# A change to a kernel

A Trainium2 kernel in Tile. Each change is traced through the code before it is run; then its result is given, and at the end why.

## The inputs

From the reference program:

~~~python
D_MODEL = 1024
BATCH = 1
SEQ = 512
DEPTH = 1
A_HEADS = 4
A_DK = 128
A_DV = 128
A_CHUNK = 64
A_W = A_HEADS * A_DK
A_V = A_HEADS * A_DV
B_HEADS = 8
B_GROUPS = 2
B_HD = 64
B_Q = B_HEADS * B_HD
B_KV = B_GROUPS * B_HD
CMP_LEN = 32
CMP_STRIDE = 16
CMP_HIDDEN = 256
SEL_LEN = 64
SEL_TOP = 16
N_LOCAL = 2
WINDOW = 512
Q_BLOCK = 128
C_HEADS = 8
C_HD = 64
C_W = C_HEADS * C_HD
C_DECAY_LORA = 64
C_AAA_LORA = 64
C_GATE_LORA = 128
LNX_EPS = 64e-5
REL_BUCKETS = 32
REL_MAX_DIST = 128
D_FF = -(-8 * D_MODEL // (3 * 256)) * 256
N_BRANCH = 3
BRANCH_W = 512
A_SPLITS = (A_W, A_W, A_V, A_V)
B_SPLITS = (B_Q, B_KV, B_KV, B_KV, B_KV, B_KV, B_KV, 3 * B_HEADS)
C_SPLITS = (C_W, C_W, C_W, C_DECAY_LORA, C_AAA_LORA, C_GATE_LORA)
A_IN = sum(A_SPLITS)
B_IN = sum(B_SPLITS)
C_IN = sum(C_SPLITS)
GATE_W = N_BRANCH * D_MODEL
IN_GROUPS = (A_IN, B_IN, C_IN, GATE_W)
N_IN = sum(IN_GROUPS)
kernel_name = "hybrid_hgrn2_nsa_rwkv7_trunk"
_first_inputs = setup_inputs
~~~

The reference program's inputs, by name, type and shape:

~~~text
x: float32 [1, 512, 1024]
c: float32 [1, 1024]
ada_w: float32 [1, 1024, 6144]
ada_b: float32 [1, 6144]
norm1_w: float32 [1, 1024]
norm2_w: float32 [1, 1024]
w_in: float32 [1, 1024, 8216]
hgrn_lb_logits: float32 [1, 512]
hgrn_norm_w: float32 [1, 512]
nsa_pe_k: float32 [1, 32, 64]
nsa_cmp_w1_k: float32 [1, 2048, 256]
nsa_cmp_w2_k: float32 [1, 256, 64]
nsa_pe_v: float32 [1, 32, 64]
nsa_cmp_w1_v: float32 [1, 2048, 256]
nsa_cmp_w2_v: float32 [1, 256, 64]
rel_bias: float32 [32, 8]
rw_mu: float32 [1, 1792]
rw_w0: float32 [1, 512]
rw_w2: float32 [1, 64, 512]
rw_a0: float32 [1, 512]
rw_a2: float32 [1, 64, 512]
rw_g2: float32 [1, 128, 512]
rw_k_k: float32 [1, 512]
rw_k_a: float32 [1, 512]
rw_r_k: float32 [1, 8, 64]
rw_lnx_w: float32 [1, 512]
rw_lnx_b: float32 [1, 512]
w_branch: float32 [1, 3, 512, 1024]
w_out: float32 [1, 1024, 1024]
ffn_w1: float32 [1, 1024, 2816]
ffn_w3: float32 [1, 1024, 2816]
ffn_w2: float32 [1, 2816, 1024]
final_norm_w: float32 [1024]
~~~

## The kernel

This version passes the check below. Parts that the changes do not touch are left out, as marked.

~~~python
from contextlib import ExitStack, nullcontext
import numpy as np
import concourse.bass as bass
import concourse.tile as tile
from concourse import mybir
from concourse._compat import with_exitstack
F32 = mybir.dt.float32
F32R = mybir.dt.float32r
U8 = mybir.dt.uint8
AF = mybir.ActivationFunctionType
ALU = mybir.AluOpType
AX = mybir.AxisListType
PSUM = bass.MemoryType.PSUM
DRAM = bass.MemoryType.DRAM
P = 128
T = 512
D = 1024
# ... lines 18 to 23 left out
TOEP = 640
# ... lines 25 to 27 left out
def _consts():
    s = np.arange(P)
    cols, masks = [], []
    def add(name, a):
        a = np.asarray(a, np.float32)
        CONST_COLS[name] = (sum(c.shape[1] for c in cols), a.shape[1])
        cols.append(a)
    def add_mask(name, a):
        MASK_COLS[name] = (sum(c.shape[1] for c in masks), a.shape[1])
# ... lines 37 to 48 left out
        same = r[:, None] // (2 * L) == c[None, :] // (2 * L)
# ... lines 50 to 62 left out
CONSTS, MASKS = _consts()
# ... lines 64 to 68 left out
for _t, _vs in enumerate(VTILES):
# ... lines 70 to 73 left out
def bc(ap, pos, n):
    a = [list(x) for x in ap.ap]
    a.insert(pos, [0, n])
    return bass.AP(tensor=ap.tensor, offset=ap.offset, ap=a)
FIRST = {k: 1 for k in range(KT)}
class Clock:
    def __init__(self):
        self.at = dict.fromkeys(("PE", "DVE", "ACT", "POOL", "SP"), 0.0)
        self.wrote, self.read, self.slots, self.seen, self.by = {}, {}, {}, {}, {}
        self.bus, self.func, self.last, self.held = 0.0, None, 0.0, 0.0
    def reset(self):
        self.at = dict.fromkeys(self.at, 0.0)
        self.wrote, self.read, self.bus = {}, {}, 0.0
    def keys(self, ap):
        t = ap.tensor
        n = t.name
        if n not in self.slots:
            tag, meta = getattr(t, "tag", None), getattr(t, "tag_meta", None)
            if meta is None:
# ... lines 93 to 98 left out
        hi = lo + sum((c - 1) * x for x, c in dims[1:])
# ... lines 100 to 115 left out
    def count(self, e, op, a, kw):
        aps = [x for x in (*a, *kw.values()) if isinstance(x, bass.AP)]
        outs = aps[:1] + [kw[x] for x in ("accum_out",) if x in kw] + ([a[7]] if op == "tensor_tensor_reduce" else [])
        ins = [x for x in aps if not any(x is o for o in outs)] + ([aps[0]] if op == "copy_predicated" else [])
        t = self.start(e, outs, ins)
        n = max(int(np.prod(x.shape[1:])) for x in aps)
        if "dma" in op:
            self.at[e] = t + {"SP": 0.1, "POOL": 0.55, "ACT": 0.1}[e]
            run = min(4 * (x.ap[-1][1] if x.ap[-1][0] == 1 else 1) for x in aps)
            size = min(int(np.prod(x.shape)) for x in aps) * 4 * min(4.0, max(1.0, 512 / run))
# ... lines 126 to 129 left out
        elif e == "ACT":
# ... lines 131 to 133 left out
            if f not in (None, self.func):
                d += 1.28 if self.func is not None else 0.0
# ... lines 136 to 139 left out
        self.at[e] = t + d
        self.end(outs, ins, t + d)
class Engine:
    def __init__(self, clock, real, name):
        self.clock, self.real, self.name = clock, real, name
    def __getattr__(self, op):
        f = getattr(self.real, op)
        def call(*a, **kw):
            r = f(*a, **kw)
            self.clock.count(self.name, op, a, kw)
            return r
        return call
class Core:
    def __init__(self, clock, nc):
        self.real, self.tensor = nc, nc.tensor
        self.vector, self.scalar, self.gpsimd, self.sync = (Engine(clock, getattr(nc, x), e) for x, e in (
            ("vector", "DVE"), ("scalar", "ACT"), ("gpsimd", "POOL"), ("sync", "SP")))
    def __getattr__(self, x):
        return getattr(self.real, x)
class Order:
    def __init__(self):
        self.clock = Clock()
        self.chains, self.tiles, self.done, self.steps = [], [], {}, []
        self.narrow, self.kind = 0.0, None
        self.rings = {x: [] for x in "gfmn"}
        self.tile = None
    @property
    def at(self):
        return self.clock.at["PE"]
    @at.setter
    def at(self, t):
        self.clock.at["PE"] = t
    def spend(self, o, l, r, turn=False):
        k, m = l.shape[0], int(np.prod(l.shape[1:]))
        n = 128 if turn else int(np.prod(r.shape[1:]))
        kind = (64 if k <= 64 else 128, 128 if turn or m > 64 else 64)
        if turn:
            c = 0.11
        elif l.dtype == F32R:
            c = n / 2400 + 0.0133
        elif kind == (128, 128):
            c = 2 * max(0.11, n / 1200 + 0.02)
        else:
            c = 2 * max(0.028 * kind[0] / 64, n / 2400 * (2 if m > 64 else 1) + 0.005)
        if kind != self.kind:
            c += 0.095
        self.kind = kind
        clock = self.clock
        t = max([clock.at["PE"]] + [clock.ready(x) + 0.07 for x in (l, r)] +
                [max(clock.read.get(x, 0.0), 0.0 if clock.by.get(x) else clock.wrote.get(x, 0.0)) + 0.07 for x in clock.keys(o)])
        if t > clock.at["PE"]:
            self.stall(t - clock.at["PE"], o, l, r)
        clock.at["PE"] = t + c
        clock.end([o], [l, r], t + c, 0.12)
    def stall(self, t, *aps):
        pass
    def chain(self, name, gen, rank, ring="m"):
        self.chains.append([name, gen, (self.at,), rank, ring])
        self.chains.sort(key=lambda c: c[3])
    def job(self, *tiles):
        self.tiles += tiles
    def mark(self, name, *aps):
        self.done[name] = max([self.at] + [self.clock.ready(x) for x in aps])
    def advance(self, c):
        t, kind = self.at, self.kind
        self.clock.last = t
        try:
            w = next(c[1])
        except StopIteration:
            self.chains.remove(c)
            self.done[c[0]] = self.clock.last
            return
        w = w if isinstance(w, tuple) else (w,)
        c[2] = tuple(self.clock.last + x if isinstance(x, (int, float)) else x for x in w)
        self.narrow = max(self.narrow, -2.0) + self.at - t
    def when(self, x):
        if isinstance(x, str):
            return self.clock.at["DVE"] - 0.1 if x == "dve" else self.room(x[1:]) if x[0] == ":" else self.done.get(x, 1e9)
        return self.clock.ready(x) if isinstance(x, bass.AP) else x
    def room(self, ring):
        r = self.rings[ring]
        return self.clock.free(r[-2]) if len(r) > 1 else 0.0
    def ready(self, c):
# ... lines 223 to 236 stand in the diff
            return 0.0
        if not self.tiles:
            return 1e9
        w = self.tiles[0]
        t = max([self.done.get(x, 1e9) for x in w.needs] + [0.0])
        if w.w is None:
            return max(t, w.next(self.clock), self.at + 0.02)
        return max(t, w.ready(self.clock), self.room(w.ring) if w.ring else 0.0)
    def product(self):
        if not self.steps:
            self.tile = self.tiles.pop(0)
            self.steps = self.tile.steps()
# ... lines 249 to 255 stand in the diff
            if side:
                self.advance(side[0])
                continue
            ready = [(self.ready(c), c) for c in self.chains]
            turn = [c for r, c in ready if r <= self.at]
            job = self.job_ready()
            if turn and (self.narrow < pace or job > self.at):
                self.advance(turn[0])
            elif job <= self.at:
                self.product()
            else:
                t = min([r for r, _ in ready] + [job])
                assert t < 1e8, ([(c[0], c[2]) for c in self.chains], [t.needs for t in self.tiles][:3], sorted(self.done))
                self.idle(t)
    def idle(self, t):
        self.narrow = min(self.narrow, 0.0)
        self.at = t
class Weights:
    def __init__(self, load, split, steps, needs=(), ring="g"):
        self.load, self.split, self.todo, self.needs, self.ring = load, split, steps, needs, ring
        self.raw = self.w = self.hi = None
    def prepare(self, clock, split):
        if self.raw is None:
            self.raw = self.load()
        if split and self.w is None:
            if self.split is None:
                self.w = self.raw
            elif self.hi is None:
                if clock.ready(self.raw) <= clock.at["PE"] + 0.2:
                    self.hi = self.split(self.raw, None)
            elif clock.ready(self.hi) <= clock.at["PE"] + 0.2:
                self.w = self.split(self.raw, self.hi)
    def next(self, clock):
        return clock.ready(self.raw if self.hi is None else self.hi) - 0.2
    def ready(self, clock):
        return max(clock.ready(x) for x in (self.w if isinstance(self.w, tuple) else (self.w,)))
    def steps(self):
        return self.todo(self.w)
class Trunk:
    def __init__(self, ctx, tc, ins, out, dbg=None):
        self.ctx, self.tc, self.i, self.out = ctx, tc, ins, out
        self.dbg = dbg or {}
        self.order = Order()
        self.nc = Core(self.order.clock, tc.nc)
        self.uid = 0
    def name(self, s):
        self.uid += 1
        return f"{s}_{self.uid}"
    def t(self, pool, shape, tag, dt=F32, **kw):
        return pool.tile(shape, dt, tag=tag, name=self.name(tag), **kw)
    def psum(self, tag):
        ps = self.t(self.ps, [P, 512], tag, bufs=2)
        self.order.rings[tag].append(ps)
        return ps
    def load(self, dst, src):
        self.nc.sync.dma_start(dst, src)
    def psg(self):
        return self.psum("g")
    def psf(self):
        return self.psum("f")
    def psm(self):
        return self.psum("m")
    def psn(self):
        return self.psum("n")
    def cst(self, name):
        a, n = CONST_COLS[name]
        return self.consts[:, a - P:a - P + n]
    def msk(self, name):
        a, n = MASK_COLS[name]
        return self.masks[:, a:a + n]
    def vec(self, name, j, n=1):
        t, r0, _ = VROWS[name]
        return self.vT[t][:, r0 + j:r0 + j + n]
    def dump(self, name, ap):
        if name in self.dbg:
            self.nc.sync.dma_start(self.dbg[name], ap)
    def mm(self, o, l, r, **kw):
        self.order.spend(o, l, r)
        return self.nc.tensor.matmul(o, l, r, **kw)
    def tr(self, o, x, ident):
        self.order.spend(o, x, x, True)
        return self.nc.tensor.transpose(o, x, ident)
    def split_w(self, src, nk, n, dst=None):
        nc = self.nc
        raw = self.t(self.wp, [P, 1024], "wraw", bufs=3)
        rv = raw[:, :nk * n].rearrange("p (k n) -> p k n", k=nk)
        self.load(rv, src.rearrange("(k p) n -> p k n", p=P))
        hi, lo = dst or (self.t(self.wp, [P, 1024], "whi", F32R, bufs=2), self.t(self.wp, [P, 1024], "wlo", F32R, bufs=2))
        f = nk * n
        nc.scalar.copy(hi[:, :f], raw[:, :f])
        nc.vector.tensor_tensor(lo[:, :f], raw[:, :f], hi[:, :f].bitcast(F32), op=ALU.subtract)
        return (hi[:, :f].rearrange("p (k n) -> p k n", k=nk), lo[:, :f].rearrange("p (k n) -> p k n", k=nk))
    def mm3(self, ps, l, r, first, last):
        mm = self.mm
        mm(ps, l[0], r[0], start=first, stop=False)
        mm(ps, l[0], r[1], start=False, stop=False)
        mm(ps, l[1], r[0], start=False, stop=last)
    def gemm_t(self, ps, w, h, nk):
        for k in range(nk):
            self.mm3(ps, (w[0][:, k], w[1][:, k]), (h[0][:, k], h[1][:, k]), k == 0, k == nk - 1)
    def setup(self):
        nc, tc, ctx, i = self.nc, self.tc, self.ctx, self.i
        self.cp = ctx.enter_context(tc.tile_pool(name="cp", bufs=1))
        self.hp = ctx.enter_context(tc.tile_pool(name="hp", bufs=1))
        self.wp = ctx.enter_context(tc.tile_pool(name="wp", bufs=2))
        self.ps = ctx.enter_context(tc.tile_pool(name="ps", bufs=4, space=PSUM))
        self.dr = ctx.enter_context(tc.tile_pool(name="dr", bufs=1, space=DRAM))
    def load_vecs(self, t, pool):
        nc, i = self.nc, self.i
        rows = self.t(pool, [sum(n for _, n in VTILES[t]), P], f"vrows{t}")
        for name, _ in VTILES[t]:
            ap = i[name]
            if name == "rw_r_k":
                ap = ap.rearrange("l (q two) d -> (l q) (two d)", two=2)
            else:
                ap = ap.rearrange("l (q p) -> (l q) p", p=P)
            _, r0, n = VROWS[name]
            nc.sync.dma_start(rows[r0:r0 + n], ap)
        return rows
    def turn_vecs(self, rows):
        nc = self.nc
        n = rows.shape[0]
        ps = self.psn()
        nc.tensor.transpose(ps[:, :n], rows, self.ident[:n, :n])
        vT = self.t(self.cp, [P, n], f"vT{len(self.vT)}")
        nc.vector.tensor_copy(vT, ps[:, :n])
        self.vT.append(vT)
        if len(self.vT) == 2:
            mn = VROWS["rw_mu"][2]
            self.omu = self.t(self.cp, [P, mn], "omu")
            nc.vector.tensor_scalar(self.omu, self.vec("rw_mu", 0, mn), -1.0, 1.0, op0=ALU.mult, op1=ALU.add)
    def setup_vecs(self):
        nc = self.nc
        self.cond = self.t(self.cp, [P, 8], "cond")
        nc.scalar.activation(self.cond, self.cT, AF.Sigmoid)
        nc.vector.tensor_tensor(self.cond, self.cond, self.cT, op=ALU.mult)
        self.adaT = self.t(self.cp, [P, 48], "adaT")
        self.mhalf = self.t(self.cp, [P, 8], "mhalf")
        nc.gpsimd.memset(self.mhalf, -0.5)
        self.ones = self.t(self.cp, [P, 1], "ones")
        nc.gpsimd.memset(self.ones, 1.0)
    def ada_sum(self, acc, k, w):
        V = self.nc.vector
        if k == 0:
            V.tensor_scalar(acc, w, self.cond[:, k:k + 1], None, op0=ALU.mult)
        else:
            V.scalar_tensor_tensor(acc, w, self.cond[:, k:k + 1], acc, op0=ALU.mult, op1=ALU.add)
    def ada_cols(self, ps, blocks, c0, step):
        nc, n = self.nc, len(blocks)
        for q in range(n):
            self.mm(ps[:, q:q + 1], blocks[q], self.ones, start=True, stop=True)
        e = (n - 1) * step + 1
        nc.vector.tensor_tensor(self.adaT[:, c0:c0 + e:step], ps[:, :n], self.vec("ada_b", c0, e)[:, ::step], op=ALU.add)
    def ada_steps(self):
        nc, pool = self.nc, self.pc
        self.ada_row = self.t(self.dr, [12, 512], "adarow")
        blocks = (6, 7, 8, 9, 4, 5, 10, 11)
        todo = [(b, k) for b in blocks for k in range(KT)]
        ahead = []
        def load(b, k):
            w = self.t(pool, [P, 512], "adaw", bufs=2)
            nc.sync.dma_start(w, self.i["ada_w"][0, k * P:(k + 1) * P, b * 512:(b + 1) * 512])
            ahead.append((b, k, w))
        load(*todo.pop(0))
        load(*todo.pop(0))
        while ahead:
            yield ahead[0][2], "dve"
            b, k, w = ahead.pop(0)
            if k == 0:
                acc = self.t(pool, [P, 512], "adacc")
            self.ada_sum(acc, k, w)
            if k < KT - 1:
                yield acc
# ... lines 429 to 443 stand in the diff
            if todo:
                load(*todo.pop(0))
    def gate_row(self, b, dst):
        self.nc.sync.dma_start(dst, self.ada_row[b:b + 1].to_broadcast([P, 512]))
    def first_gemm(self, xs, pool):
        nc, V = self.nc, self.nc.vector
        h = self.h
        s1 = self.t(self.cp, [P, 8], "s1")
        offs = (1536, 1664, 512, 640, 0, 1024)
        pss = [self.psm(), self.psm(), self.psg(), self.psf(), self.psg(), self.psf()]
        pa, px = self.psn(), self.psn()
        def ada(k):
            if k not in self.first_a:
                return
            aw, n = self.first_a[k]
            acc = self.t(pool, [P, 2, 2, P], "facc", bufs=2)[:, :, :n]
            for kk in range(KT):
                self.ada_sum(acc, kk, aw[:, :, kk])
            for x in range(n):
                self.ada_cols(pa[:, 2 * (k + x):2 * (k + x) + 2], [acc[:, 0, x], acc[:, 1, x]], k + x, 8)
            V.scalar_tensor_tensor(s1[:, k:k + n], self.adaT[:, 8 + k:8 + k + n], 1.0, self.vec("norm1_w", k, n), op0=ALU.add, op1=ALU.mult)
        def products(ks):
            w = []
            for k in ks:
                raw = self.first_w[k]
                whi = self.t(self.wp, [P, 1024], "whi", F32R, bufs=2)
                wlo = self.t(self.wp, [P, 1024], "wlo", F32R, bufs=2)
                nc.scalar.copy(whi[:, :768], raw[:, :768])
                V.tensor_tensor(wlo[:, :768], raw[:, :768], whi[:, :768].bitcast(F32), op=ALU.subtract)
                w.append((whi, wlo))
            for q in range(6):
                qs = slice(q * P, (q + 1) * P)
                for k, (whi, wlo) in zip(ks, w):
                    self.mm3(pss[q], (whi[:, qs], wlo[:, qs]), (h[0][:, k], h[1][:, k]), k == 0, k == KT - 1)
        ada(0)
        ada(1)
        self.modulate(xs, 0, px, h, s1[:, 0:1], self.adaT[:, 0:1], pool)
        for k in range(KT):
            if k + 2 < KT:
                ada(k + 2)
            if k + 1 < KT:
                self.modulate(xs, k + 1, px, h, s1[:, k + 1:k + 2], self.adaT[:, k + 1:k + 2], pool)
            if k != KT - 2:
                products((k,) if k < KT - 1 else (k - 1, k))
        return h, dict(zip(offs, pss))
    def first_load(self, k, pool, ada):
        nc = self.nc
        if ada:
            n = FIRST[k]
            m = max(FIRST.values())
            aw = self.t(pool, [P, 2, KT, m * P], "aw", bufs=6 // m)[:, :, :, :n * P]
            for a in range(2):
                nc.sync.dma_start(aw[:, a], self.i["ada_w"][0, :, a * 1024 + k * P:a * 1024 + (k + n) * P].rearrange("(k p) n -> p k n", p=P))
            self.first_a[k] = aw, n
            return
        raw = self.first_w[k] = self.t(pool, [P, 768], "fw", bufs=8)
        rows = self.i["w_in"][0, k * P:(k + 1) * P, C_OFF:C_OFF + 1792]
        nc.sync.dma_start(raw[:, 0:256], rows[:, 1536:1792])
        nc.sync.dma_start(raw[:, 256:512], rows[:, 512:768])
        nc.sync.dma_start(raw[:, 512:768].rearrange("p (a n) -> p a n", a=2), rows.rearrange("p (a n) -> p a n", n=256)[:, 0:5:4, 0:128])
    def rstd(self, dst, ss, scale, eps):
        n = ss.shape[1]
        self.nc.vector.tensor_scalar(dst, ss, scale, eps, op0=ALU.mult, op1=ALU.add)
        self.nc.gpsimd.tensor_tensor(dst, dst, self.mhalf[:, :n], op=ALU.pow)
    def normed(self, dst, x, r):
        self.nc.vector.tensor_scalar(dst[:, :512], x[:, :512], r, None, op0=ALU.mult)
        self.nc.scalar.mul(dst[:, 512:], x[:, 512:], r)
    def norm_x(self, xs, pool):
        nc = self.nc
        ss = self.t(self.cp, [P, 4], "ss")
        rs = self.t(self.cp, [P, 4], "rs")
        for j in range(4):
            junk = self.h[0][:, 2 * j:2 * j + 2].rearrange("p k t -> p (k t)")
            nc.scalar.activation(junk, xs[j], AF.Square, accum_out=ss[:, j:j + 1])
            self.rstd(rs[:, j:j + 1], ss[:, j:j + 1], 1.0 / D, 1e-6)
            self.normed(xs[j], xs[j], rs[:, j:j + 1])
    def modulate(self, xs, k, ps, h, s1, sh, pool, dve=False):
        nc = self.nc
        for j in range(4):
            nc.tensor.transpose(ps[:, j * P:(j + 1) * P], xs[j][:, k * P:(k + 1) * P], self.ident)
# ... lines 524 to 532 left out
    def load_w(self, src, nk, n):
        raw = self.t(self.wp, [P, 1024], "wraw", bufs=3)
        rv = raw[:, :nk * n].rearrange("p (k n) -> p k n", k=nk)
# ... lines 536 to 539 left out
        return raw
    def cut_w(self, raw, hi, nk, n):
        nc, f = self.nc, nk * n
        if hi is None:
            hi = self.t(self.wp, [P, 1024], "whi", F32R, bufs=2)
            nc.scalar.copy(hi[:, :f], raw[:, :f])
            return hi
        lo = self.t(self.wp, [P, 1024], "wlo", F32R, bufs=2)
        nc.vector.tensor_tensor(lo[:, :f], raw[:, :f], hi[:, :f].bitcast(F32), op=ALU.subtract)
        return tuple(x[:, :f].rearrange("p (k n) -> p k n", k=nk) for x in (hi, lo))
    def full(self, src, h, end, needs=()):
        st = []
        def steps(w):
# ... lines 553 to 559 left out
        return Weights(lambda: self.load_w(src, KT, P), lambda raw, hi: self.cut_w(raw, hi, KT, P), steps, needs)
    def proj(self, off, h, tag, n=128):
        ps = self.psum(tag)
# ... lines 563 to 565 left out
    def c_setup(self, first):
        nc = self.nc
        self.ck = {}
        lora = self.lora = self.c_shift(first.pop(1536), 12, "lora")
        nc.scalar.activation(lora[:64], lora[:64], AF.Tanh)
        xg = self.xg = self.c_shift(first.pop(1664), 13, "xg")
        nc.scalar.activation(xg, xg, AF.Sigmoid)
        for off, j, tag, bufs in ((512, 4, "k", 2), (0, 0, "r", 1), (1024, 8, "v", 2), (640, 5, "k", 2)):
            self.ck[off] = self.c_shift(first.pop(off), j, tag, bufs)
    def c_shift(self, ps, j, tag, bufs=1):
        nc = self.nc
        o = self.t(self.pc, [P, T], tag, bufs=bufs)
        nc.scalar.activation(o, ps, AF.Identity, scale=self.omu[:, j:j + 1])
        nc.vector.scalar_tensor_tensor(o[:, 1:], ps[:, :T - 1], self.vec("rw_mu", j), o[:, 1:], op0=ALU.mult, op1=ALU.add)
        return o
    def c_tile(self, nm, p, h, needs=()):
        off, j, bufs = {"r": (0, 0, 1), "k": (512, 4, 2), "v": (1024, 8, 2)}[nm]
        def end(ps):
            self.ck[off + 128 * p] = self.c_shift(ps, j + p, nm, bufs)
            self.order.mark(f"{nm}{p}", self.ck[off + 128 * p])
        return self.full(self.i["w_in"][0, :, C_OFF + off + 128 * p:C_OFF + off + 128 * p + 128], h, end, needs)
    def c_tools(self, pool):
# ... lines 588 to 599 left out
        def each(f):
            ps = self.psm()
# ... lines 602 to 616 left out
        def maps(f):
            for odd in range(2):
                ps = self.psm()
# ... lines 620 to 623 left out
        def turned(src, with_=None):
            ps = self.psm()
            for c in range(4):
                z = src[:, 2 * c:2 * c + 2].rearrange("p a b -> p (a b)")
                if with_ is None:
# ... lines 629 to 649 left out
    def c_pre(self, p):
        nc, pool, mm, done = self.nc, self.pc, self.mm, self.order.done
# ... lines 652 to 662 left out
        pss = [self.psm(), self.psm()]
# ... lines 664 to 682 left out
        k = self.ck.pop(512 + 128 * p)
# ... lines 684 to 695 left out
        r = self.ck.pop(128 * p)
# ... lines 697 to 707 left out
        done[f"g{p}"] = self.order.at
        NB = self.c_blocks(N)
        yield f"v{p}"
        v = s["v"] = self.ck.pop(1024 + 128 * p)
        psb = self.psm()
# ... lines 713 to 715 left out
        done[f"b{p}"] = self.order.at
        self.order.chain(f"P{p}", self.c_subst(NB, s), 1, None)
# ... lines 718 to 724 left out
    def c_pair(self, p, y):
        nc, pool, mm, done = self.nc, self.pc, self.mm, self.order.done
# ... lines 727 to 745 left out
        done[f"G{p}"] = self.order.at
# ... lines 747 to 765 left out
        for q in range(2):
            ps = self.psm()
# ... lines 768 to 775 left out
        for odd, ps in maps(lambda o, h, s: mm(o, PQ[h, s, 0:64], bs[h, s], start=True, stop=True)):
# ... lines 777 to 781 left out
        for odd, ps in maps(zd):
            V.tensor_tensor(by(ZD)[:, :, odd], ps, bc(wend[:, odd::2], 2, 64), op=ALU.mult)
        yield "now"
        for odd, ps in maps(lambda o, h, s: mm(o, PQ[h, s, 0:64], GB[h, s, 1], start=True, stop=True)):
# ... lines 786 to 792 left out
        for c in range(1, 7):
            ps = self.psm()
# ... lines 795 to 805 left out
        for odd, ps in maps(out):
            V.tensor_tensor(by(c64(Y))[:, :, odd], by(c64(Y))[:, :, odd], ps, op=ALU.add)
        self.order.chain(f"T{p}", self.c_tail(p, x, Y, s["bon"], g2), 0.2)
        yield "now"
    def c_tail(self, p, x, Y, bon, g2):
# ... lines 811 to 820 left out
        ps = self.psm()
        self.mm(ps, g2, self.xg, start=True, stop=True)
        V.tensor_tensor(Y, Y, ps, op=ALU.mult)
# ... lines 824 to 856 left out
    def split_act(self, hi, lo, src, scale=1.0):
        self.nc.scalar.mul(hi, src, scale)
        self.nc.vector.scalar_tensor_tensor(lo, src, scale, hi.bitcast(F32), op0=ALU.mult, op1=ALU.subtract)
# ... lines 860 to 871 left out
    def a_pair_tiles(self, off, h, nm, func, name, needs=()):
        st = []
        def steps(kh):
            def of(w):
                def step(j, kk):
# ... lines 877 to 880 left out
                    if kh == 1 and j % 2 == 1 and kk == 3:
# ... lines 882 to 885 left out
                        if j == 3:
                            self.order.mark(name, self.a_[nm])
# ... lines 888 to 890 left out
        return [Weights(lambda kh=kh: self.load_w(src[kh], 4, 256), lambda raw, hi: self.cut_w(raw, hi, 4, 256), steps(kh), needs, "f" if kh == 0 else None) for kh in range(2)]
    def a_tile(self, nm, hd, h, needs=()):
        nc, pool = self.nc, self.pa
        def end(ps):
# ... lines 895 to 903 left out
            self.order.mark(f"{nm}A{hd}", self.a_[nm], *([self.a_["K"]] if nm == "f" else []))
        off = A_OFF + (0 if nm == "q" else 512) + 128 * hd
        return self.full(self.i["w_in"][0, :, off:off + 128], h, end, needs)
    def a_mixer(self, y):
        nc, pool, done = self.nc, self.pa, self.order.done
        V = nc.vector
        mm, tr = self.mm, self.tr
        for hd in range(4):
# ... lines 912 to 922 left out
            done[f"qd{hd}"] = self.order.at
# ... lines 924 to 956 left out
            done[f"fd{hd}"] = self.order.at
# ... lines 958 to 980 left out
            done[f"A{hd}"] = self.order.at
            yield "now"
    def b_bias(self, pool):
# ... lines 984 to 989 left out
        row = self.t(self.wp, [P, 1024], "wraw", bufs=3)[:8, :TOEP]
        for c0, n in ((0, 512), (512, TOEP - 512)):
            ps = self.psn()
            nc.tensor.matmul(ps[:8, :n], rb, oh[:, c0:c0 + n], start=True, stop=True)
            nc.vector.tensor_copy(row[:, c0:c0 + n], ps[:8, :n])
        d = self.t(self.dr, [8, TOEP], "toep8")
        nc.sync.dma_start(d, row)
        return d
    def b_later(self, row):
        yield 40.0
        self.b_spread(row)
    def b_spread(self, row):
        self.toep = self.t(self.dr, [P, 8, TOEP], "toep")
        for hd in range(8):
            self.nc.sync.dma_start(self.toep[:, hd], row[hd:hd + 1].to_broadcast([P, TOEP]))
    def b_tiles(self, h):
# ... lines 1006 to 1008 left out
        def key(nm, off):
            def end(ps):
                kT[nm] = self.t(pool, [P, T], "b" + nm)
                nc.scalar.copy(kT[nm], ps)
                self.order.mark("b" + nm, kT[nm])
# ... lines 1014 to 1019 left out
        gt = self.t(pool, [P, 4, 24], "bgt")
        st = []
        def value(kq):
            rows = w_in[kq * 256:(kq + 1) * 256]
            src = [rows[:, B_OFF + 896:B_OFF + 1024], rows[:, B_OFF + 1152:B_OFF + 1304]]
            def steps(w):
                def step(j):
# ... lines 1027 to 1032 left out
                    if kq == 3:
                        nc.scalar.copy(vg[:, j, :256], st[j][:, :256])
                        nc.scalar.activation(gt[:, j], st[j][:, 256:280], AF.Sigmoid)
                return [lambda j=j: step(j) for j in range(4)]
            return Weights(lambda: self.load_w(src, 2, 280), lambda raw, hi: self.cut_w(raw, hi, 2, 280), steps, (), None)
        self.bproj = qT, kT, vg, gt
        return {**{nm: key(nm, off) for nm, off in (("kc", 512), ("vc", 640), ("ks", 768), ("kw", 1024))},
                "q": [query(i) for i in range(4)], "v": [value(kq) for kq in range(4)]}
    def b_prep(self, proj):
        nc, pool = self.nc, self.pb
        V = nc.vector
        qT, kT, vg, gt = proj
# ... lines 1045 to 1075 left out
    def b_mixer(self, proj, y):
# ... lines 1077 to 1079 left out
        qT, kT, vg, gt = proj
        hf = [slice(0, 64), slice(64, 128)]
        W, KS, kcT, vc4, Q = self.bheld
        for i in (0, 1, 2, 3):
# ... lines 1084 to 1107 left out
            V.tensor_tensor(sm, sm, gt[:, i].rearrange("p (h b) -> p h b", b=3)[:, :, 0], op=ALU.mult)
# ... lines 1109 to 1115 left out
            for b in (1, 2):
                for a0 in (0, 2):
                    PT = [self.t(pool, [P, 4, 2, P], "bpt", bufs=5) for e in range(2)]
                    for a in (a0, a0 + 1):
                        for e in range(2):
                            hd = e * 4 + a
                            pss = self.psm()
# ... lines 1123 to 1129 left out
                            V.tensor_tensor(st[:, 1:2], st[:, 1:2], gt[:, i, hd * 3 + b:hd * 3 + b + 1], op=ALU.mult)
# ... lines 1131 to 1138 left out
                    order = [(e, s) for s in range(nb) for e in (1, 0)]
                    head = product(*order[0])
                    with tc.issue_after(head.ins):
                        for e, s in order[1:]:
# ... lines 1143 to 1149 left out
    def b_compress(self):
# ... lines 1151 to 1154 left out
        for n, nm in enumerate(("nsa_pe_k", "nsa_pe_v")):
            nc.sync.dma_start(per[16 * n:16 * n + 16], self.i[nm][0].rearrange("(j two) d -> j (two d)", two=2))
        yield per
        ps = self.psn()
# ... lines 1159 to 1165 left out
        for n, (nm, _, w2n) in enumerate(kinds):
# ... lines 1167 to 1182 left out
        yield tuple(x for b in blks for x in b)
        self.order.done["blk"] = self.order.at
# ... lines 1185 to 1194 left out
        ps = self.psn()
# ... lines 1196 to 1200 left out
        ps = self.psn()
# ... lines 1202 to 1213 left out
        ps = self.psn()
# ... lines 1215 to 1220 left out
    def b_compress_tiles(self):
        self.bblk, self.bhid = [], []
        def tile(jq):
            def load():
                w1 = self.t(self.wp, [P, 1024], "wraw", bufs=3).rearrange("p (n j c) -> p n j c", n=2, j=2)
                for n, nm in enumerate(("nsa_cmp_w1_k", "nsa_cmp_w1_v")):
                    self.nc.sync.dma_start(w1[:, n], self.i[nm][0, 2 * jq * P:(2 * jq + 2) * P].rearrange("(j p) c -> p j c", p=P))
                return w1
            def step(w1):
                if jq == 0:
                    self.bhid.append(self.psf())
                for j in (2 * jq, 2 * jq + 1):
                    for n in range(2):
                        self.mm(self.bhid[0][64 * n:64 * n + 62, :256], self.bblk[n][j // 8][:, j % 8].rearrange("p g n -> p (g n)"), w1[:, n, j % 2],
                                start=(j == 0), stop=(j == 15), tile_position=(0, 64 * n))
                if jq == 7:
                    self.order.mark("hid", self.bhid[0])
            return Weights(load, None, lambda w1: [lambda: step(w1)], ("blk",), "f" if jq == 0 else None)
        return [tile(jq) for jq in range(8)]
    def gate(self, b, m, h, dst):
        ps = self.proj(G_OFF + 1024 * b + 128 * m, h, "f")
# ... lines 1242 to 1245 left out
    def gate_tiles(self, b, h):
        def tile(m):
            off = G_OFF + 1024 * b + 128 * m
            def end(ps):
                self.nc.scalar.activation(self.merged[:, m], ps, AF.Sigmoid)
            return self.full(self.i["w_in"][0, :, off:off + 128], h, end, ("pm",))
        return [tile(m) for m in range(8)]
    def merge(self, b, y, h, blocks=False):
# ... lines 1254 to 1257 left out
        for m in range(8):
# ... lines 1259 to 1262 left out
            raw = self.t(self.wp, [P, 1024], "wraw", bufs=3)
            hi = self.t(self.wp, [P, 1024], "whi", F32R, bufs=2)
            lo = self.t(self.wp, [P, 1024], "wlo", F32R, bufs=2)
            rv = raw[:, :512].rearrange("p (k n) -> p k n", k=4)
            if b == 1:
                for g in range(2):
                    nc.sync.dma_start(rv[64 * g:64 * g + 64], src[256 * g:256 * g + 256].rearrange("(k d) n -> d k n", d=64))
            else:
                nc.sync.dma_start(rv, src.rearrange("(k p) n -> p k n", p=P))
            nc.scalar.copy(hi[:, :512], raw[:, :512])
            V.tensor_tensor(lo[:, :512], raw[:, :512], hi[:, :512].bitcast(F32), op=ALU.subtract)
            ps = self.psf()
            self.gemm_t(ps, (hi[:, :512].rearrange("p (k n) -> p k n", k=4), lo[:, :512].rearrange("p (k n) -> p k n", k=4)), y, 4)
            if b == 0:
                V.tensor_tensor(merged[:, m], ps, merged[:, m], op=ALU.mult)
            else:
                sg = sgs[m]
                V.scalar_tensor_tensor(sg, sg, 1.0, ps, op0=ALU.add, op1=ALU.mult)
                nc.gpsimd.tensor_tensor(merged[:, m], merged[:, m], sg, op=ALU.add)
            yield
    def run(self):
        nc, tc, ctx, i = self.nc, self.tc, self.ctx, self.i
        V = nc.vector
        self.setup()
        mid = ExitStack()
        with tc.using_default_side("right"):
            self.yp = mid.enter_context(tc.tile_pool(name="yp", bufs=1))
            self.pbr = mid.enter_context(tc.tile_pool(name="pbr", bufs=1, reuse_waits="tile"))
        pcs, pas = ExitStack(), ExitStack()
        self.cc = pcs.enter_context(tc.tile_pool(name="cc", bufs=1))
        with tc.tile_pool(name="p0", bufs=1) as p0:
            self.cT = self.t(self.cp, [P, 8], "cT")
            nc.sync.dma_start(self.cT, i["c"].rearrange("l (q p) -> p (l q)", p=P))
            xs = []
            self.first_a, self.first_w = {}, {}
            self.first_load(0, p0, True)
            self.first_load(1, p0, True)
            for j in range(4):
                x = self.t(p0, [P, D], "x", bufs=4)
                nc.sync.dma_start(x, i["x"][0, j * P:(j + 1) * P])
                xs.append(x)
            self.ident = self.t(self.cp, [P, P], "ident")
            nc.sync.dma_start(self.ident, i["consts"][:, :P])
            self.vT = []
            vrows = [self.load_vecs(0, p0), None]
            self.first_load(0, p0, False)
            for k in range(1, KT):
                if k > 1 and k in FIRST:
                    self.first_load(k, p0, True)
                self.first_load(k, p0, False)
            vrows[1] = self.load_vecs(1, p0)
            self.consts = self.t(self.cc, [P, CONSTS.shape[1] - P], "consts")
            nc.sync.dma_start(self.consts, i["consts"][:, P:])
            raw = self.t(p0, [P, MASKS.shape[1]], "masks0")
            nc.sync.dma_start(raw, i["masks"])
            self.masks = self.t(self.cc, [P, MASKS.shape[1]], "masks", U8)
            nc.gpsimd.tensor_copy(self.masks, raw)
            self.setup_vecs()
            self.h = self.new_h()
            self.norm_x(xs, p0)
            self.turn_vecs(vrows[0])
            h, first = self.first_gemm(xs, p0)
            self.turn_vecs(vrows[1])
            row = self.b_bias(p0)
        self.pc = pcs.enter_context(tc.tile_pool(name="pc", bufs=1))
        with tc.using_default_side("right"):
            self.pa = pas.enter_context(tc.tile_pool(name="pa", bufs=1))
        yc, ya = self.new_y(), self.new_y()
        order = self.order
        self.cp_, self.a_ = {}, {}
        with tc.manual_schedule():
            order.clock.reset()
            self.c_setup(first)
            order.done.update({x: order.clock.at["DVE"] for x in ("now", "k0", "r0", "v0", "k1")})
            order.chain("C", self.c_main(yc), 0)
            order.chain("pre", self.c_pres(), 0.3)
            order.chain("A", self.a_mixer(ya), 0.5, "n")
            order.chain("D", self.ada_steps(), 5, None)
            order.chain("spread", self.b_later(row), 6, None)
            bt = self.b_tiles(h)
            av = lambda n, *x: self.a_pair_tiles(A_OFF + 1024 + 256 * n, h, "av", AF.Identity, f"av{n}", x)
            sg = lambda n, *x: self.a_pair_tiles(A_OFF + 1536 + 256 * n, h, "asg", AF.Sigmoid, f"sg{n}", x)
            af = lambda nm, hd, *x: self.a_tile(nm, hd, h, x)
            cr = lambda nm, p, *x: self.c_tile(nm, p, h, x)
            order.job(af("q", 0), af("f", 0), *av(0), cr("r", 1, "b0"), cr("v", 1), *sg(0), af("q", 1, "qd0"), af("f", 1, "fd0"),
# ... lines 1348 to 1353 stand in the diff
            pks = ExitStack()
            with tc.using_default_side("right"):
                self.pm = pas.enter_context(tc.tile_pool(name="pm", bufs=1, reuse_waits="tile"))
# ... lines 1357 to 1365 stand in the diff
        pcs.close()
        self.yq = ctx.enter_context(tc.tile_pool(name="yq", bufs=1, reuse_waits="tile"))
        with tc.tile_pool(name="pb", bufs=1, reuse_waits="tile") as self.pb:
            yb = self.new_y()
            prep = self.b_prep(self.bproj)
            for _ in self.merge(0, ya, h):
                next(prep, None)
            for _ in prep:
                pass
            with tc.high_priority():
                self.b_mixer(self.bproj, yb)
            self.dump("yb", yb)
        with tc.tile_pool(name="wo", bufs=1, reuse_waits="tile") as wo:
            for _ in self.merge(2, yc, h):
                pass
            whi = [self.t(wo, [P, D], f"wohi{k}", F32R) for k in range(KT)]
            wlo = [self.t(wo, [P, D], f"wolo{k}", F32R) for k in range(KT)]
            for m, _ in enumerate(self.merge(1, yb, h, True)):
                for k in range(max(0, m - 2), m - 1 if m < 7 else KT):
                    raw = self.t(self.wp, [P, D], "wraw", bufs=3)
                    self.load(raw, i["w_out"][0, k * P:(k + 1) * P])
                    self.split_act(whi[k], wlo[k], raw)
            self.dump("merged", self.merged)
            mhi = self.t(self.pbr, [P, 4, T], "bq", F32R), self.t(self.yp, [P, 4, T], "y", F32R, bufs=2)
            mhi = [mhi[k // 4][:, k % 4] for k in range(KT)]
            mlo = self.t(self.yp, [P, 4, T], "y", F32R, bufs=2)
            mlo = [self.t(self.pbr, [P, T], "b" + nm, F32R) for nm in ("kc", "vc", "ks", "kw")] + [mlo[:, k] for k in range(4)]
            for k in range(KT):
                self.split_act(mhi[k], mlo[k], self.merged[:, k])
            gt = []
            for q in range(2):
                gt.append(self.t(self.pm, [P, T], "msg", bufs=2))
                self.gate_row(4 + q, gt[q])
            x2t = self.t(self.yq, [P, 2, D], "yhi"), self.t(self.yq, [P, 2, D], "ylo")
            x2 = [x2t[j // 2][:, j % 2] for j in range(4)]
            xn = [self.merged[:, 2 * j:2 * j + 2].rearrange("p a t -> p (a t)") for j in range(4)]
            ss = self.t(self.cp, [P, 4, 2], "ss2")
            rs = self.t(self.cp, [P, 4], "rs")
            for j in range(4):
                tj = slice(j * P, (j + 1) * P)
                nc.sync.dma_start(x2[j], i["x"][0, tj])
                for q in range(2):
                    cq = slice(q * 512, (q + 1) * 512)
                    ps = self.psg() if q else self.psf()
                    for k in range(KT):
                        self.mm3(ps, (mhi[k][:, tj], mlo[k][:, tj]), (whi[k][:, cq], wlo[k][:, cq]), k == 0, k == KT - 1)
                    tmp = self.t(wo, [P, 512], "wtmp")
                    V.tensor_tensor(tmp, ps, gt[q], op=ALU.mult)
                    V.tensor_tensor(x2[j][:, cq], x2[j][:, cq], tmp, op=ALU.add)
                    nc.scalar.activation(tmp, x2[j][:, cq], AF.Square, accum_out=ss[:, j, q:q + 1])
                    if q == 0:
                        V.tensor_scalar(rs[:, j:j + 1], ss[:, j, 0:1], 1.0 / D, 1e-6, op0=ALU.mult, op1=ALU.add)
                V.tensor_scalar(rs[:, j:j + 1], ss[:, j, 1:2], 1.0 / D, rs[:, j:j + 1], op0=ALU.mult, op1=ALU.add)
                nc.gpsimd.tensor_tensor(rs[:, j:j + 1], rs[:, j:j + 1], self.mhalf[:, 0:1], op=ALU.pow)
                self.dump(f"x2_{j}", x2[j])
                self.normed(xn[j], x2[j], rs[:, j:j + 1])
                if j == 0:
                    nc.scalar.activation(self.t(wo, [P, 1], "wsig"), rs[:, 0:1], AF.Sigmoid)
        with tc.tile_pool(name="p2", bufs=1, reuse_waits="tile") as p2:
            h2 = self.new_h()
            s1 = self.t(self.cp, [P, 8], "s1")
            V.scalar_tensor_tensor(s1, self.adaT[:, 32:40], 1.0, self.vec("norm2_w", 0, 8), op0=ALU.add, op1=ALU.mult)
            for k in range(KT):
                self.modulate(xn, k, self.psn() if k % 2 else self.psm(), h2, s1[:, k:k + 1], self.adaT[:, 24 + k:25 + k], p2, k % 2 == 1)
        pas.close()
        mid.close()
        with tc.tile_pool(name="p3", bufs=1, reuse_waits="tile") as p3:
            ghi, glo = [], []
            for j in range(NFF):
                ghi.append(self.t(p3, [P, T], f"ghi{j}", F32R))
                glo.append(self.t(p3, [P, T], f"glo{j}", F32R))
            for j in range(NFF):
                js = slice(j * P, (j + 1) * P)
                p1, p3_ = (self.psm(), self.psn()) if j % 2 else (self.psg(), self.psf())
                w1, w3 = (self.split_w(i[nm][0, :, js], KT, P, [self.t(p3, [P, 1024], f"w{nm}{x}", F32R) for x in range(2)] if j == 1 else None)
                          for nm in ("ffn_w1", "ffn_w3"))
                with tc.high_priority() if j == 0 else nullcontext():
                    self.gemm_t(p1, w1, h2, KT)
                self.gemm_t(p3_, w3, h2, KT)
                sg = self.t(p3, [P, T], "fsg", bufs=2)
# ... lines 1446 to 1449 left out
            gt = self.t(p3, [P, D], "gt2")
            for q in range(2):
                self.gate_row(10 + q, gt[:, q * 512:(q + 1) * 512])
# ... lines 1453 to 1456 left out
            def close(j, c, nb, ps):
                tmp = self.t(p3, [P, 512], "ftmp", bufs=2)[:, :c.stop - c.start]
                V.tensor_tensor(tmp, ps, gt[:, c], op=ALU.mult)
# ... lines 1460 to 1485 left out
            pss = [self.psm(), self.psm(), self.psn(), self.psn()]
# ... lines 1487 to 1508 left out
def trunk_kernel(ctx: ExitStack, tc: tile.TileContext, ins, out, dbg=None):
    Trunk(ctx, tc, ins, out, dbg).run()
# ... lines 1511 to 1529 left out
~~~

## The check

Each version is built for the chip and then run in the instruction-level simulator with its race detector on. The run must end, and the outputs must be finite and agree with the reference within bounds. A version can fail by a data race, a semaphore race, a deadlock, NaN or inf, wrong values, a read of memory that it has not written, or a refusal by the build. The simulator fills memory that was never written with NaN and refuses most reads of bytes that still belong to an earlier tile. Tile gives a tile its slot at its first write; tiles of one tag take their slots in the order in which the code first writes them, while other ready work may be reordered; a deadlock over slots is found when the kernel is built.

## Change 1, to the kernel above

~~~diff
--- before.py
+++ after.py
@@ -223,14 +223,20 @@
         t = max(map(self.when, c[2]))
         return max(t, self.room(c[4])) if c[4] else t
     def tend(self):
-        loaded = sum(w.raw is not None and w.w is None for w in self.tiles)
+        loaded = sum(w.raw is not None and (w.w is None or w.split is None) for w in self.tiles)
+        loaded += bool(self.steps and self.tile.split is None)
         for x, w in enumerate(self.tiles[:4]):
             if w.raw is None:
                 if loaded >= 3:
                     break
                 w.prepare(self.clock, 0)
                 loaded += 1
-        if self.tiles:
+        for x, w in enumerate(self.tiles[:3]):
+            if all(n in self.done for n in w.needs):
+                if x and self.tiles[0].hi is None:
+                    self.tiles.insert(0, self.tiles.pop(x))
+                break
+        if self.tiles and all(n in self.done for n in self.tiles[0].needs):
             self.tiles[0].prepare(self.clock, 1)
     def job_ready(self):
         if self.steps:
@@ -249,7 +255,7 @@
         t = self.at
         self.steps.pop(0)()
         self.narrow -= 0.8 * (self.at - t)
-    def run(self, until=None, pace=1.5):
+    def run(self, until=None, pace=4):
         while until not in self.done and (self.chains or self.tiles or self.steps):
             self.tend()
             side = [c for c in self.chains if not c[4] and self.ready(c) <= self.at]
@@ -429,15 +435,15 @@
                 if todo:
                     load(*todo.pop(0))
                 continue
-            yield acc, ":m"
-            ps = self.psm()
             if 6 <= b < 10:
-                self.ada_cols(ps, [acc[:, q * P:(q + 1) * P] for q in range(4)], 4 * b, 1)
+                yield acc, ":m"
+                self.ada_cols(self.psm(), [acc[:, q * P:(q + 1) * P] for q in range(4)], 4 * b, 1)
             else:
                 row = self.t(pool, [1, 512], "adaw", bufs=2)
                 nc.sync.dma_start(row, self.i["ada_b"][:, b * 512:(b + 1) * 512])
+                yield acc, row, ":m"
+                ps = self.psm()
                 self.mm(ps[:1], self.ones, acc, start=True, stop=True)
-                yield row, ps
                 nc.vector.tensor_tensor(row, row, ps[:1], op=ALU.add)
                 yield row
                 nc.sync.dma_start(self.ada_row[b:b + 1], row)
@@ -1348,6 +1354,8 @@
                       cr("k", 2, "g0"), bt["kc"], bt["vc"], af("q", 2, "qd1"), cr("r", 2, "b1"), cr("v", 2, "G0"), af("f", 2, "fd1"),
                       *av(1, "A1"), *sg(1, "A1"), bt["ks"], af("q", 3, "qd2"), bt["kw"], cr("k", 3, "g1"), af("f", 3, "fd2"),
                       cr("r", 3, "b2"), cr("v", 3, "G1"), *bt["q"], *bt["v"])
+            kt, gt = self.b_compress_tiles(), self.gate_tiles(0, h)
+            order.job(*gt[:2], *[x for n in range(4) for x in (kt[2 * n], kt[2 * n + 1], gt[2 + n])], *gt[6:])
             order.run("A")
             self.dump("ya", ya)
             pas.close()
@@ -1357,9 +1365,7 @@
                 self.pk = pks.enter_context(tc.tile_pool(name="pk", bufs=1, reuse_waits="tile"))
             self.merged = self.t(self.pm, [P, KT, T], "merged")
             order.done["pm"] = order.at
-            kt, gt = self.b_compress_tiles(), self.gate_tiles(0, h)
             order.chain("K", self.b_compress(), 4, "n")
-            order.job(*gt[:4], *[x for n in range(4) for x in (kt[2 * n], kt[2 * n + 1], gt[4 + n])])
             order.run()
         self.dump("yc", yc)
         pks.close()
~~~

### Trace

1. The diff, hunk by hunk.
- Hunk 1, `tend`: `loaded` also counts loaded tiles with `split is None` and the running unsplit tile. One of the first three tiles may move to the front, and the split waits for `needs`. Touches tags "wraw" (3 slots), "whi" and "wlo" (2 each), and the job order.
- Hunk 2: `pace` goes from 1.5 to 4. Touches the interleaving of chains and jobs.
- Hunk 3, `ada_steps`: in the row branch `psm()` is taken after `yield acc, row, ":m"`, and the yield between matmul and add goes. Touches PSUM tag "m" and tag "adaw".
- Hunks 4 and 5: `kt` and `gt` tiles are created and queued before `order.run("A")`, with 2 leading gate tiles instead of 4. Touches `merged`, PSUM tags "f" and "g", and "wraw".

2. Hunks 4 and 5: are names used before they exist? `b_compress_tiles` only sets `self.bblk, self.bhid = [], []` and builds closures. `gate_tiles` names `self.merged` inside `end`, which needs "pm". `order.done["pm"]` is set after `self.merged = ...`. Loads use `self.wp`, open from `setup`. `job_ready` takes `self.done.get(x, 1e9)` over `needs`, so neither kind of tile runs early.

3. Is every tile queued once? `gt[:2]`, then n=0 gives kt0, kt1, gt2, and n=3 gives kt6, kt7, gt5, then `gt[6:]`. That is gt0..gt7 and kt0..kt7, each once.

4. Can `run("A")` trip `assert t < 1e8`? If gt0 heads the queue, `job` is 1e9. Chain A needs only tiles queued earlier, so either it or the chain it waits on has a finite time, and the loop leaves once "A" is in `done`.

5. When does a tile move forward? The loop stops at the first of three tiles with its needs met. It moves if `x` is nonzero and `tiles[0].hi is None`. A head with unmet needs is no longer split, so its `hi` is None and the move happens. With nothing moved, the head is split only if its needs are met, so "whi" and "wlo" are written in the order of use.

6. Which tiles with met needs can pass, and do they reuse a tag?
- `cr("v", 1)` has no needs and sits behind `cr("r", 1, "b0")`. Tag "v" has `bufs` 2: v0 from `c_setup` and v1 fit together.
- `sg(0)`, `bt["kc"]`, `bt["vc"]`, `bt["ks"]`, `bt["kw"]`, `bt["q"]` and `bt["v"]` have no needs. Keys use their own tags "b"+nm.
- `af("q", 2, "qd1")`: "qd1" follows q1, so q tiles keep their order; f tiles likewise through "fd".
- `cr("r", 2, "b1")` needs `c_pre(1)`, which pops r1, so r1 comes first.
- `cr("v", 2, "G0")` can pass r2, and its need still frees a "v" slot. `cr("k", 3, "g1")` follows k2 or passes it only with g1 done. At g1 both k0 and k1 have been read up to the `done[f"g{p}"]` line, so two slots serve.

7. Do multi-tile accumulations stay in order and adjacent? The `av` and `sg` pairs share needs, so kh=0 precedes kh=1. Once kh=0 runs, kh=1 is head with needs met, and the loop breaks at x=0. value(0..3) have no needs, so they keep their order too. A blocked tile therefore cannot slip between kh=0 and kh=1 while the "f" banks are held. kt tiles all need "blk", so jq runs 0..7 in order.

8. Gate tiles passing kt0. In the second `run`, after gt1 the queue is kt0, kt1, gt2. Without "blk", gt2 is at x=2 and moves forward. Then the window is kt0, kt1, kt2, none ready, and jobs wait for chain K. `bhid` is one `psf()` tile held from jq=0 to jq=7. Gate tiles use the default `ring="g"`, though the steps of `full` are left out. The `start=(j == 0)` matmuls for n=0 and n=1 write partitions 0..61 and 64..125. The Trainium skill, "PSUM — Partial Sum Buffer", says groups in different quadrants of a bank are independent. That code is unchanged.

9. Can "wraw" be asked for a fourth slot? A slot is live from load until the `lo` cut, or until the step for unsplit tiles. The new count covers both cases, and a load is issued only when `loaded < 3`.
- A move frees slots out of load order: with A, B, C loaded and B moved, B is cut first and D loads while A still holds its slot.
- With a free pool, D takes B's slot, whose readers are already written in the code.
- Were slots strictly rotated, D would wait on A's cut, written later on ACT and DVE, and SP would block. Tile allocates from a free pool, so D gets B's slot; only first writes of the tag are ordered.

10. Can a moved tile have `raw is None`, so that `prepare(self.clock, 1)` loads uncounted? Loads go in queue order, so loaded tiles form a prefix. If the tile at x≤2 is unloaded, at most x tiles ahead hold slots, plus a running unsplit tile.
- Three held with the tile at x=2 unloaded needs two blocked tiles and a running kt tile. A kt tile has a single step, written in the same `product` call that pops it, so none is running when `tend` counts.
- A head that is unloaded while a kt tile runs would need `loaded` of 3 with no loaded tile queued, but the count is then 1.
- In step 8's case, kt0 and kt1 hold two slots and gt2 takes the third. The limit is 3.

11. `b_compress` may allocate "wraw" in lines left out; that cannot be checked. kt0 and kt1 may now sit loaded earlier, but their readers are the kt matmuls, which depend on chain K only through `bblk`.

12. Pools across `pas.close()`. Tiles still queued after "A" that write `pa`: all `av`, `sg` and `af` tiles feed chain A's last head, so they finish first. Moves only advance ready tiles, and `pm` and `pk` open after the close.

13. Hunk 3. At k=7, `acc` has been summed from `w`, and `ahead` holds one tile of the next block.
- "adaw" has 2 slots: the next block's `w` and `row`, which takes the slot of the consumed `w`.
- `row` is loaded from `ada_b`, then `ps[:1]` is written with `start=True` and added straight after, so the "m" tile is held over no yield.
- The next `load` follows the store of `row` to `ada_row`.
- Operands are unchanged: DVE reads one PSUM input. `gate_row` reads rows 4, 5, 10, 11, all written.

14. Hunk 2. A larger `pace` lets chains advance further before a product. Data needs go through named yields such as `yield f"v{p}"`, and Tile adds the semaphores, so only emission order changes. Chains holding "m" tiles across yields are partly left out; `room` is a time estimate and the ring logic is unchanged.

15. Weighing. No fault is certain from the printed lines. The riskiest access is the "wraw" load after a moved tile, closed by the `loaded >= 3` break with the widened count. A slot deadlock from the new interleaving, through lines left out, is possible and would show at build. The forecast is a pass.

Verdict before the run: it passes the check (chance of passing: 66 in 100).

### Result

The version passed the check.

## Why change 1 passed

A near version deadlocked:

~~~text
DeadlockException: Deadlock detected!
Tile wraw_853_4924 (needed by I-4925, InstDMACopy from kernel.py::148) is waiting for a slot of tag 'wraw' of pool 'wp' (bufs=3); all of that tag's slots are held by wraw_835_4818, wraw_844_4893, wraw_851_4917.
If the tiles on a line above must be live at the same time, raise bufs= for their tag or give some of them another tag.
  line 1531, in kernel: with tile.TileContext(nc, schedule_with_timeline_sim=True) as tc:
~~~

From that version to this one:

~~~diff
--- before.py
+++ after.py
@@ -224,5 +224,6 @@
         return max(t, self.room(c[4])) if c[4] else t
     def tend(self):
-        loaded = sum(w.raw is not None and w.w is None for w in self.tiles)
+        loaded = sum(w.raw is not None and (w.w is None or w.split is None) for w in self.tiles)
+        loaded += bool(self.steps and self.tile.split is None)
         for x, w in enumerate(self.tiles[:4]):
             if w.raw is None:
~~~

The easiest place to break is the count of live "wraw" tiles. The tag has `bufs=3`, and `tend` issues a load only while `loaded < 3`. The tiles of `b_compress_tiles` pass `None` as `split`, so `prepare` sets `self.w = self.raw`, and their matmuls read the raw tile itself. Its slot stays live until `step(w1)` is written.

The near version counts `w.raw is not None and w.w is None`. An unsplit tile leaves that count once it is prepared at the head, while its slot is still held. One more load can then be issued, four live tiles in all. The message matches: wraw_853_4924 waits while wraw_835_4818, wraw_844_4893 and wraw_851_4917 hold all 3 slots. It does not name the jobs; one holder is likely a kt tile. Its step was likely written behind other work that waited on a DMA held up by the blocked load.

The passing version adds `or w.split is None`, so a prepared unsplit tile counts while queued, and `bool(self.steps and self.tile.split is None)` would cover one whose steps are pending. The tiles of `b_compress_tiles` have a single step, written in the same `product` call that pops them, so in the printed code only the first term changes the count. The rule comes from the code and the message: at most 3 live tiles of the tag. The old count also stands in the original kernel. There the head never changed place and likely the order of emission let the slot free in time; not run in isolation.

The trace in hindsight. Steps 9 and 10 decided it: a slot lives until the `lo` cut or the unsplit step, and the widened count holds loads to 3. The near run shows the old count deadlocks with this job order.

Step 12 is false in "all `av`, `sg` and `af` tiles feed chain A's last head": the tiles of head 0, such as `af("q", 0)`, feed earlier heads. Its conclusion, that all finish before "A", stands.

Step 7 is false in "Once kh=0 runs, kh=1 is head" and in "cannot slip between". When the first tile of `sg(0)` moves past a blocked `cr("r", 1, "b0")`, that tile stands between the pair. If "b0" is done before the first tile is popped, it runs before the second. Such a tile comes from `full`, whose default ring is "g", so it likely takes no "f" bank; the steps of `full` are left out.

Steps 6, 8, 11, 12 and 14 rested on left-out lines (`c_pre`, `full`, `b_compress`, `a_mixer`, the chains). The pass settles the build-time slot deadlock doubt of steps 9, 11 and 15 for this schedule; it settles nothing about the chip.

To carry over. When a change reorders or advances jobs in a hand-written prefetch queue, check that the counter limiting loads counts every tile until its last reader is written, including tiles read raw, against the tag's `bufs`.
